# A change to a kernel

A Trainium2 kernel in raw Bass. Each change is traced through the code before it is run; then its result is given, and at the end why.

## The inputs

From the reference program:

~~~python
D_MODEL = 1024
BATCH = 1
SEQ = 512
DEPTH = 2
D_MIX = D_MODEL
D_SGU = D_MIX // 2
SGU_GROUPS = 4
SGU_GROUP_DIM = D_SGU // SGU_GROUPS
CHUNK = 128
D_ATTN = D_MIX - D_SGU
N_HEADS = 4
HEAD_DIM = D_ATTN // N_HEADS // 2
V_HEAD_DIM = 2 * HEAD_DIM
ROT_DIM = HEAD_DIM // 4
ROPE_THETA = 500000.0
Q_BLOCK = 128
D_FF = 2816
CONV_WIDTH = 3
EPS = 1e-6
D_IN = 2 * D_SGU + 3 * D_ATTN
_first_inputs = first_inputs
_narrow_inputs = first_inputs
DEPTH_2 = 1
D_RNN = D_MODEL // 2
RNN_BLOCKS = 8
RNN_BLOCK = D_RNN // RNN_BLOCKS
CONV_WIDTH_2 = 4
LRU_C = 8.0
N_HEADS_2 = 8
HEAD_DIM_2 = 64
N_KV = 2
REP = N_HEADS_2 // N_KV
D_ATT = N_HEADS_2 * HEAD_DIM_2
CMP_LEN = 32
CMP_STRIDE = 16
CMP_HIDDEN = 256
SLC_BLOCK = 64
SLC_TOPK = 16
WINDOW = 512
Q_BLOCK_2 = 64
D_FF_2 = 4 * D_MODEL
NEG = -1e30
FORCED = 1e4
_drawn_inputs = setup_inputs
def setup_inputs(seed=0):
    out = dict(first_inputs(seed))
    for name, value in second_inputs(seed + 1).items():
        if name != "x":
            out[name + "_2"] = value
    return out
def setup_inputs(seed=0):
    import zlib
    import numpy as np
    out = dict(_drawn_inputs(seed))
    spreads = {}
    factors = {'ada_b_2': 4.934,
     'conv_b_2': 7.848,
     'lru_ba_2': 64.0,
     'lru_bx_2': 24.291,
     'cmp_pos_k_2': 8.0,
     'cmp_pos_v_2': 3.628,
     'norm_rnn_out_2': 4.921,
     'norm_att_out_2': 4.714,
     'post_norm_mix_2': 3.405,
     'pre_norm_mlp_2': 3.27,
     'post_norm_mlp_2': 3.619}
    for name, (base, spread) in spreads.items():
        noise = np.random.default_rng([zlib.crc32(name.encode()), seed]).standard_normal(out[name].shape)
        drawn = base * np.exp(spread * noise) if base else spread * noise
        out[name] = __import__('jax').numpy.asarray(drawn.astype(out[name].dtype))
    for name, factor in factors.items():
        out[name] = (out[name] * factor).astype(out[name].dtype)
    return out
~~~

## The kernel

This version passes the check below. Parts that the changes do not touch are left out, as marked.

~~~python
from contextlib import ExitStack
import numpy as np
import concourse.bass as bass
from concourse import mybir
F32 = mybir.dt.float32
F32R = mybir.dt.float32r
I32 = mybir.dt.int32
ALU = mybir.AluOpType
ACT = mybir.ActivationFunctionType
AX = mybir.AxisListType
P = 128
S = 512
NT = S // P
D = 1024
DT = D // P
DEPTH = 2
HALF = D // 2
HT = HALF // P
HEADS = 4
FF = 2816
FG = FF // 256
# ... lines 22 to 27 left out
NCMP = (S - CMP_LEN) // CMP_STRIDE + 1
ROT = 16
THETA = 500000.0
LRU_C = 8.0
# ... lines 32 to 34 left out
LAMBDA_INIT = [0.8 - 0.6 * float(np.exp(-0.3 * l)) for l in range(DEPTH)]
ROWS0 = {}
_n = 0
for _name, _k in (("attn_norm", DEPTH * DT), ("ffn_norm", DEPTH * DT), ("final_norm", DT), ("sgu_v_norm", DEPTH * HT),
                  ("subln_gain", DEPTH), ("pre_norm_mix_2", DT), ("post_norm_mix_2", DT), ("pre_norm_mlp_2", DT),
                  ("post_norm_mlp_2", DT), ("conv_b_2", HT), ("conv_w_2", TAPS2 * HT), ("lru_ba_2", HT),
                  ("lru_bx_2", HT), ("lru_lambda_2", HT), ("norm_rnn_out_2", HT), ("norm_att_out_2", HT)):
    ROWS0[_name] = (_n, _k)
# ... lines 43 to 48 stand in the diff
ATT_STEPS = 16 + 7
LOWEST = -3.0e38
ROUND = 12582912.0
TWO_PI = (2 * float(np.pi), 6.28125, 0.0019350051879882812, float(2 * np.pi - 6.28125 - 0.0019350051879882812))
PI_BELOW = 3.1415925
def constants():
    ident = np.eye(P, dtype=np.float32)
    half = ROT // 2
# ... lines 57 to 71 left out
    return np.concatenate([ident, rot.T, causal, alibi, alibi_c, invf, seen], axis=1)
C_ID, C_ROT, C_CAUSAL, C_ALIBI = 0, P, 2 * P, 2 * P + S
C_ALIBIC = C_ALIBI + S
C_INVF = C_ALIBIC + NT * NCMP
C_SEEN = C_INVF + 1
NCONST = C_SEEN + 1
class Stripe:
    def __init__(self, kind, quarters, g0):
        self.kind, self.quarters, self.g0 = kind, quarters, g0
def plan():
    order, g = {}, 0
    def add(name, kind, quarters):
        nonlocal g
# ... lines 85 to 92 stand in the diff
        add(("out", l, 0), "F", 4)
        add(("out", l, 1), "F", 4)
# ... lines 95 to 139 left out
    def take(self, key, bank, quarter=None, counted=True):
        self.use[key] = (bank, self.n[bank], self.f[bank], quarter)
        self.n[bank] += 1
        if quarter is None and counted:
            self.f[bank] += 1
# ... lines 145 to 154 left out
NU = len(UNITS)
PV_BEFORE = [sum(1 for x in UNITS[:v] if x[1] != "c") for v in range(NU + 1)]
# ... lines 157 to 169 stand in the diff
        norm(("attn", l))
# ... lines 171 to 177 stand in the diff
            for t in range(4):
                b.take(("rope", name, l, t), 4 + t % 2)
# ... lines 180 to 195 left out
        norm(("ffn", l))
        b.ffn[l] = list(b.n)
# ... lines 198 to 203 stand in the diff
        for t in range(4):
            b.take((name, t), t, st[name,].g0 + t)
# ... lines 206 to 243 left out
    def add(e, k):
        nonlocal sq
        out[e] = (len(out), sq, k)
        sq += k
# ... lines 248 to 266 left out
def build(nc, a):
    STR = plan()
    BK = bank_plan(STR)
    NRM = norm_plan()
    SPL = split_plan()
    stripes = list(STR.values())
    by_quarter = [(st, q) for st in stripes for q in range(st.quarters)]
    with ExitStack() as ctx:
        def sb(name, shape, dt=F32, where=ctx):
            return where.enter_context(nc.sbuf_tensor(name, shape, dt))
        def sem(name):
            return ctx.enter_context(nc.semaphore(name))
        raw = [sb(f"raw{i}", [P, 4096]) for i in range(2)]
# ... lines 280 to 284 left out
        zb = sb("zb", [P, 4096])
        zc = sb("zc", [P, 2048])
        zd = sb("zd", [P, 3328])
        tb = sb("tb", [P, 3, S])
        sq = sb("sq", [P, 2, S])
        rt = sb("rt", [P, S])
        rstd = sb("rstd", [P, S])
        const = sb("const", [P, NCONST])
# ... lines 293 to 299 stand in the diff
        cw2 = [sb(f"cw2_{i}", [P, 2, P]) for i in range(2)]
        with ExitStack() as part:
# ... lines 302 to 304 left out
        with ExitStack() as part:
            zy = sb("zy", [P, 4096], F32, part)
# ... lines 307 to 309 left out
        ps = [ctx.enter_context(nc.psum_tensor(f"ps{i}", [P, S], F32)) for i in range(8)]
        full = [sem(f"full{i}") for i in range(8)]
        free = [sem(f"free{i}") for i in range(8)]
# ... lines 313 to 320 stand in the diff
        c_ready, mod_ready = sem("c_ready"), sem("mod_ready")
        ang_ready, rope_ready = sem("ang_ready"), sem("rope_ready")
        lam_dots, lam_exp, lam_ready = sem("lam_dots"), sem("lam_exp"), sem("lam_ready")
        h_set = sem("h_set")
        sq_ready, sq_used = sem("sq_ready"), sem("sq_used")
        rstd_ready = sem("rstd_ready")
        val_ready, hi_ready, lo_ready = sem("val_ready"), sem("hi_ready"), sem("lo_ready")
        dve_seq = sem("dve_seq")
        act_seq = sem("act_seq")
        vss_ready, vroot_ready, vn_ready, qk_ready = (sem("vss_ready"), sem("vroot_ready"), sem("vn_ready"),
                                                      sem("qk_ready"))
        max_ready, exp_ready, probs_ready, pv_done, o_ready = (sem("max_ready"), sem("exp_ready"), sem("probs_ready"),
                                                               sem("pv_done"), sem("o_ready"))
        conv_begun, conv_tap, silu_done, par_ready = (sem("conv_begun"), sem("conv_tap"), sem("silu_done"),
                                                      sem("par_ready"))
# ... lines 336 to 338 left out
        sp_abs, sp_ready = sem("sp_abs"), sem("sp_ready")
        bias_ready, y_zero, y_out, y_sent = sem("bias_ready"), sem("y_zero"), sem("y_out"), sem("y_sent")
        def filled(e, key):
            b, _, f, quarter = BK[key]
            if quarter is None:
                e.wait_ge(full[b], f + 1)
            else:
                e.wait_ge(quarter_done, quarter + 1)
            return ps[b]
        def emptied(e, key):
            b, n = BK[key][:2]
            e.wait_ge(free[b], n + 1)
        def freed(key):
            return free[BK[key][0]]
        def tiles(buf, k=4):
            return buf.rearrange("p (t s) -> p t s", t=k)
        ident = const[:, C_ID:C_ID + P]
# ... lines 356 to 359 left out
        xin = tiles(za[:, :])
        rows = [zb[:, i * P:(i + 1) * P] for i in range(6)]
        sguw = tiles(zb[:, 1024:2048], 8)
        lamv = tiles(zb[:, 2048:2560], 8)
        lamp = tiles(zb[:, 2560:2816], 4)
# ... lines 365 to 367 left out
        cosT, sinT = zd[:, 0:512], zd[:, 512:1024]
        wsT = tiles(zd[:, 1024:2048], 8)
        sgub = tiles(zd[:, 2048:3072], 8)
        scores = [zy[:, i * 1024:(i + 1) * 1024].rearrange("p (m s) -> p m s", m=2) for i in range(2)]
# ... lines 372 to 377 stand in the diff
            return cols[:, 0, c:c + k]
        nmx, lsum, rec = small[:, 0:4], small[:, 4:8], small[:, 8:12]
        vss = small[:, 12:28]
        lamd, lame, lamneg, subg = small[:, 28:32], small[:, 32:36], small[:, 36:38], small[:, 38:40]
        eps, zero1 = small[:, 40:41], small[:, 41:42]
        mxs = small[:, 44:48]
        mod = more[:, 0:ADA_T]
        gs1, gs2, pg1, pg2 = (more[:, 48 + 8 * i:56 + 8 * i] for i in range(4))
        csilu = more[:, 80:88]
        spt = more[:, 88:116]
# ... lines 388 to 406 left out
        def landed_value(st):
            return 32 * (st.index // 2 + 1)
        block = ctx.enter_context(nc.Block())
        @block.sync
        def _(sp):
            def room(name):
# ... lines 413 to 423 stand in the diff
                    sp.dma_start(dst, src).then_inc(landed[slot], 16)
            def load_f(name, w):
                slot = room(name)
                r = raw[slot][:, 0:DT * w.shape[1]].rearrange("p (k c) -> p k c", k=DT)
                v = w.rearrange("(k p) c -> p k c", p=P)
                two(slot, [(r[:, 0:4], v[:, 0:4]), (r[:, 4:8], v[:, 4:8])])
            def load_up(slot, l, j):
                r = raw[slot][:, :].rearrange("p (h k c) -> p h k c", h=2, k=DT)
                v = a["w_up"][l].rearrange("(k p) c -> p k c", p=P)
                two(slot, [(r[:, i], v[:, :, bass.ds(j * 256 + i * FF, 256)]) for i in range(2)])
# ... lines 434 to 457 stand in the diff
                load_f((name,), w2[:, j * 512:(j + 1) * 512])
            load_f(("kw",), w2[:, 2048:2328])
# ... lines 460 to 492 left out
        def _(pool):
# ... lines 494 to 500 left out
            def lo(g, value, used):
# ... lines 502 to 505 left out
                pool.tensor_tensor(split_quarter(st.kind, w_lo, g % 4, q), raw_quarter(st.kind, raw[st.index % 2], q),
                                   split_quarter(st.kind, w_hi.bitcast(F32), g % 4, q), ALU.subtract)\
                    .then_inc(wlo_ready, 1)
# ... lines 509 to 517 left out
                lo(g, g + 1, g - 3)
# ... lines 519 to 526 stand in the diff
                    v = v.rearrange("(r p) -> r p", p=P)
                elif len(v.shape) == 2:
# ... lines 529 to 560 stand in the diff
                if q == 0:
                    act.wait_ge(landed[st.index % 2], landed_at)
                if used is not None:
                    act.wait_ge(quarter_done, used)
                act.activation(split_quarter(st.kind, w_hi, g % 4, q), raw_quarter(st.kind, raw[st.index % 2], q),
                               ACT.Copy).then_inc(whi_ready, 1)
# ... lines 567 to 578 left out
            def root(e, width):
# ... lines 580 to 584 left out
                act.activation(rt[:, :], ps[b][:, :], ACT.Sqrt, bias=eps, scale=1.0 / width).then_inc(free[b], 1)
            def split_hi(k, src, dst):
                act.wait_ge(val_ready, k + 1)
                act.activation(dst, src, ACT.Copy).then_inc(hi_ready, 1)
            def split_tiles(name, count, at):
                for f in range(count):
# ... lines 591 to 609 stand in the diff
                    squares(("attn", l), lambda f: h[:, f, :], lambda f: (free[f], BK["x", f][1] + 1))
# ... lines 611 to 615 left out
                for t in range(4):
                    ensure(g0 + t + 1 + LOOK)
# ... lines 618 to 628 stand in the diff
                        act.activation((qT, kT)[j][:, t, :], filled(act, (name, l, t))[:, :], ACT.Copy,
                                       scale=0.125 if j == 0 else 1.0).then_inc(freed((name, l, t)), 1)
                ensure(g0 + 20 + LOOK)
                for t in range(NT):
                    act.activation(va[:, t, :], filled(act, ("va", l, t))[:, :], ACT.Copy)\
                        .then_inc(freed(("va", l, t)), 1)
# ... lines 635 to 837 left out
        def _(dve):
            chain = [0]
            def link(ins):
                chain[0] += 1
                ins.then_inc(dve_seq, 1)
                dve.wait_ge(dve_seq, chain[0])
# ... lines 844 to 851 left out
            def norm_split(e, name, count, src, gain, at, shift=None):
# ... lines 853 to 856 left out
                for f in range(count):
                    k = SPL[name] + f
                    t = tb[:, k % 3, :]
                    if k >= 3:
                        dve.wait_ge(lo_ready, k - 2)
                    ins = dve.scalar_tensor_tensor(t, src(f), gain(f), rstd[:, :], ALU.mult, ALU.mult)
                    if shift is not None:
                        link(ins)
                        ins = dve.tensor_scalar(t, t, shift(f), None, ALU.add)
                    ins.then_inc(val_ready, 1)
# ... lines 867 to 944 stand in the diff
                        emptied(dve, ("x", f))
                else:
# ... lines 947 to 952 stand in the diff
                    dve.tensor_reduce(vss[:, 4 * t:4 * t + 4], tiles(tb[:, t % 3, :]), AX.X, ALU.add)\
# ... lines 954 to 956 left out
                link(dve.reciprocal(vss, vss))
                for t in range(NT):
# ... lines 959 to 964 stand in the diff
                        x_ = (qT, kT)[j][:, t, :]
# ... lines 966 to 968 left out
                        dve.tensor_tensor(tb[:, n % 3, :], filled(dve, ("rope", name, l, t))[:, :], sinT, ALU.mult)\
                            .then_inc(freed(("rope", name, l, t)), 1)
# ... lines 971 to 973 left out
                        dve.tensor_tensor(x_, x_, tb[:, n % 3, :], ALU.add).then_inc(qk_ready, 1)
                dve.wait_ge(sgub_in, 16)
# ... lines 976 to 1000 left out
                            dve.tensor_tensor_reduce(scores[n % 2][:, m, 0:w], filled(dve, ("S", l, n, m))[:, 0:w],
                                                     causal[:, S - w:S], 1.0, LOWEST, ALU.add, ALU.max,
                                                     mxs[:, c:c + 1]).then_inc(freed(("S", l, n, m)), 1)
# ... lines 1004 to 1036 left out
                for m in range(DT):
                    dve.tensor_tensor(h[:, m, :], h[:, m, :], filled(dve, ("out", l, m))[:, :], ALU.add)\
                        .then_inc(freed(("out", l, m)), 1)
                for m in range(4, DT):
                    emptied(dve, ("out", l, m))
# ... lines 1042 to 1049 stand in the diff
                            cv = (l * FG + j) * 4 + t + 1
                            dve.wait_ge(conv_begun, cv)
                            dve.scalar_tensor_tensor(rb[t][:, 1:S], ps[t][:, 0:S - 1], cpar[:, 4 * t + 1:4 * t + 2],
                                                     rb[t][:, 1:S], ALU.mult, ALU.add).then_inc(conv_tap, 1)
                            dve.wait_ge(conv_tap, cv)
                            dve.scalar_tensor_tensor(rb[t][:, 2:S], ps[t][:, 0:S - 2], cpar[:, 4 * t:4 * t + 1],
                                                     rb[t][:, 2:S], ALU.mult, ALU.add).then_inc(free[t], 1)
                        dve.wait_ge(free[2 * i + 1], n0[2 * i + 1] + j + 1)
                        dve.wait_ge(silu_done, (l * FG + j) * 2 + i + 1)
                        dve.tensor_tensor(rb[2 * i], rb[2 * i], rb[2 * i + 1], ALU.mult).then_inc(val_ready, 1)
# ... lines 1060 to 1078 stand in the diff
            norm_rstd(("final",))
# ... lines 1080 to 1085 stand in the diff
            for t in range(HT):
                dve.wait_ge(xr_begun, t + 1)
                b = filled(dve, ("x_rnn", t))
                for back in (1, 2, 3):
                    ins = dve.scalar_tensor_tensor(xc[:, t, back:S], b[:, 0:S - back],
# ... lines 1091 to 1094 left out
                ins.then_inc(freed(("x_rnn", t)), 1)
# ... lines 1096 to 1223 left out
        def _(pe):
            def bank(key):
                b, n = BK[key][:2]
                if n:
                    pe.wait_ge(free[b], n)
                return ps[b]
# ... lines 1230 to 1264 left out
            def tokens_narrow(key, g, width):
                wh, wl = quarter(g)
                out = bank(key)
                for t in range(NT):
                    for k in range(DT):
                        last = product(out[:, t * width:(t + 1) * width], n_hi[:, k, t * P:(t + 1) * P],
                                       n_lo[:, k, t * P:(t + 1) * P], wh[:, k * width:(k + 1) * width],
# ... lines 1272 to 1315 stand in the diff
                        tokens([("va", l, t) for t in range(NT)], STR["va", l].g0)
                    for t in range(4):
                        emptied(pe, (name, l, t))
                        out = bank(("rope", name, l, t))
                        pe.matmul(out[:, :], rotT, (qT, kT)[j][:, t, :], start=True, stop=True)\
                            .then_inc(full[BK["rope", name, l, t][0]], 1)
# ... lines 1322 to 1375 left out
                def down(g, j, turn, kn, split):
                    pe.wait_ge(lo_ready, split + kn * j + kn)
                    for q in range(4):
                        pe.wait_ge(whi_ready, g + q + 1 + turn)
                        pe.wait_ge(wlo_ready, g + q + 1 + turn)
# ... lines 1381 to 1388 left out
                gq = STR["up", l, 1].g0
                up(STR["up", l, 0].g0, 0, SPL["ffn", l])
                with pe.Fori(1, FG) as j:
# ... lines 1392 to 1397 stand in the diff
                features([(name, t) for t in range(4)], STR[name,].g0, SPL["mix2",] if name == "g_rnn" else None)
            features([("kvs", t) for t in range(3)], STR["kvs",].g0)
# ... lines 1400 to 1403 left out
            pe.wait_ge(blk_in, 16 * 4)
# ... lines 1405 to 1524 left out
~~~

## The check

Each version is built for the chip and then run in the instruction-level simulator with its race detector on. The run must end, and the outputs must be finite and agree with the reference within bounds. A version can fail by a data race, a semaphore race, a deadlock, NaN or inf, wrong values, a read of memory that it has not written, or a refusal by the build. The simulator fills memory that was never written with NaN and refuses most reads of bytes that still belong to an earlier tile. The race detector takes semaphore waits and drains, with what follows from them, as order. Queue order serves between TensorE's matmuls and transposes, except in the row-tile case below; on another engine it does not order a compute instruction's write after an earlier compute instruction's read, whatever the distance. It also counts as data races, when nothing orders them, two engines on one PSUM bank and 32-partition quadrant, reads included; two matmuls from different row tiles of one tiling mode into one bank and quadrant; and two Pool instructions in which different Q7 cores both read or both write the same 16 partitions, the cores being counted from each operand's start partition. A wait on an engine's compute instruction covers its earlier compute instructions. Most reads of SBUF or PSUM bytes last written under another tensor's name are refused, padding included.

## Change 1, to the kernel above

~~~diff
--- before.py
+++ after.py
@@ -43,6 +43,7 @@
     _n += _k
 NROWS0 = _n
 ADA_T = 6 * DT
+ADA_W = ADA_T * P // 2
 FT = 2 * FF // P
 POS_ROW = ADA_T + DT
 NROWS = [NROWS0, POS_ROW + 32] + [2 * FT] * 4
@@ -85,8 +86,6 @@
         order[name] = Stripe(kind, quarters, g)
         order[name].index = len(order) - 1
         g += quarters
-    for j in range(ADA_T // 4):
-        add(("ada", j), "F", 0)
     for l in range(DEPTH):
         for name, kind in (("u", "F"), ("vs", "T"), ("q", "F"), ("k", "F"), ("va", "T")):
             add((name, l), kind, 4)
@@ -157,13 +156,9 @@
 def bank_plan(st):
     b = Banks()
     b.ffn = {}
-    b.take("cols0", 0)
-    b.take("cols1", 1)
-    for l in range(DEPTH):
-        b.take(("wsT", l), 2 + l)
-    b.take("ada", 4)
     for f in range(DT):
         b.take(("x", f), f)
+    b.take("cols0", 0)
     def norm(e):
         b.take(("norm", e), 7, counted=False)
     for l in range(DEPTH):
@@ -171,7 +166,12 @@
         for t in range(4):
             b.take(("u", l, t), t, st["u", l].g0 + t)
         for t in range(NT):
-            b.take(("vs", l, t), 3 + t if t else 3, st["vs", l].g0 + 3)
+            b.take(("vs", l, t), 3 + t, st["vs", l].g0 + 3)
+        if l == 0:
+            b.take("cols1", 0)
+            b.take("cols2", 1)
+            for m in range(DEPTH):
+                b.take(("wsT", m), 2 + m)
         for name in ("q", "k"):
             for t in range(4):
                 b.take((name, l, t), t, st[name, l].g0 + t)
@@ -198,6 +198,7 @@
         for t in range(4):
             b.n[t] += FG
             b.n[4 + t] += 2 * FG
+        b.take(("ada", l), 0)
     norm(("final",))
     norm(("mix2",))
     for name in ("g_rnn", "x_rnn", "q2"):
@@ -293,7 +294,7 @@
         ones = sb("ones", [P, P])
         cols = sb("cols", [P, 6, P])
         par = sb("par", [P, DEPTH, FG * 16])
-        cpar = sb("cpar", [P, 16])
+        cpar = sb("cpar", [P, 17])
         small = sb("small", [P, 48])
         more = sb("more", [P, 144])
         blkw = sb("blkw", [P, 2, HT, P])
@@ -313,8 +314,9 @@
         landed = [sem(f"landed{i}") for i in range(2)]
         whi_ready, wlo_ready = sem("whi_ready"), sem("wlo_ready")
         quarter_done = sem("quarter_done")
-        ada_used = sem("ada_used")
-        consts_in, rows_in, x_in, pos_in = sem("consts_in"), sem("rows_in"), sem("x_in"), sem("pos_in")
+        ada_in, ada_used = sem("ada_in"), sem("ada_used")
+        consts_in, x_in, pos_in = sem("consts_in"), sem("x_in"), sem("pos_in")
+        gains_in, rows_in = sem("gains_in"), sem("rows_in")
         lam_in, sguw_in, sgub_in, cw2_in = sem("lam_in"), sem("sguw_in"), sem("sgub_in"), sem("cw2_in")
         ones_set, sgu_masked = sem("ones_set"), sem("sgu_masked")
         blk_zero, blk_in = sem("blk_zero"), sem("blk_in")
@@ -372,6 +374,7 @@
         probs = [zy[:, 2048 + i * 512:2560 + i * 512] for i in range(2)]
         pT = [zy[:, 3072 + i * 512:3584 + i * 512] for i in range(2)]
         scores2 = [zy[:, i * 512:(i + 1) * 512] for i in range(4)]
+        ada_w, ada_sum = zb[:, 0:ADA_W], zy[:, 0:ADA_W]
         pTc = zd[:, 2752:3264]
         def col(name, i=0, k=1):
             c = ROWS0[name][0] + i
@@ -413,11 +416,8 @@
                 i = STR[name].index
                 if i >= 2:
                     old = stripes[i - 2]
-                    if old.quarters:
-                        sp.wait_ge(whi_ready, old.g0 + old.quarters)
-                        sp.wait_ge(wlo_ready, old.g0 + old.quarters)
-                    else:
-                        sp.wait_ge(ada_used, i - 1)
+                    sp.wait_ge(whi_ready, old.g0 + old.quarters)
+                    sp.wait_ge(wlo_ready, old.g0 + old.quarters)
                 return i % 2
             def two(slot, pairs):
                 for dst, src in pairs:
@@ -434,24 +434,57 @@
             def load_down(slot, l, j):
                 two(slot, [(raw[slot][:, k * D:(k + 1) * D], a["w_down"][l][bass.ds(j * 256 + k * P, P), :])
                            for k in range(2)])
-            for j in range(ADA_T // 4):
-                load_f(("ada", j), a["ada_w_2"][0][:, j * 512:(j + 1) * 512])
+            def late_loads():
+                def row(tile, at, src, k):
+                    sp.dma_start(rows[tile][at:at + k, :], src).then_inc(rows_in, 16)
+                sp.dma_start(sguw, a["sgu_w_spatial"].rearrange("l g p q -> p (l g) q")).then_inc(sguw_in, 16)
+                sp.dma_start(zd[:, 2048:3072],
+                             a["sgu_b_spatial"].rearrange("l g p -> (l g p)").partition_broadcast(P))\
+                    .then_inc(sgub_in, 16)
+                row(1, 0, a["ada_b_2"].rearrange("l (r p) -> (l r) p", p=P), ADA_T)
+                row(1, ADA_T, a["c_2"].rearrange("l (r p) -> (l r) p", p=P), DT)
+                for j, name in enumerate(("cmp_pos_k_2", "cmp_pos_v_2")):
+                    row(1, POS_ROW + 16 * j, a[name].rearrange("l (j e) d -> (l j) (e d)", e=2), 16)
+                for l in range(DEPTH):
+                    for j in range(3):
+                        row(2 + 2 * l + j // 2, FT * (j % 2), a["conv_w"][l, j, :].rearrange("(r p) -> r p", p=P), FT)
+                    row(3 + 2 * l, FT, a["conv_b"][l, :].rearrange("(r p) -> r p", p=P), FT)
+                for j, name in enumerate(("cmp_w2_k_2", "cmp_w2_v_2")):
+                    for dup in range(2):
+                        sp.dma_start(cw2[j][:, :, 64 * dup:64 * dup + 64],
+                                     a[name][0].rearrange("(m p) d -> p m d", p=P)).then_inc(cw2_in, 16)
+                sp.wait_ge(blk_zero, 1)
+                for j, name in enumerate(("lru_wa_2", "lru_wx_2")):
+                    for e in range(2):
+                        sp.dma_start(blkw[64 * e:64 * e + 64, j, :, 64 * e:64 * e + 64],
+                                     a[name][0].rearrange("(t e) i j -> e i t j", e=2)[e]).then_inc(blk_in, 16)
+            def load_ada(l, k):
+                sp.dma_start(ada_w, a["ada_w_2"][0][bass.ds(k * P, P), l * ADA_W:(l + 1) * ADA_W]).then_inc(ada_in, 16)
+            sp.dma_start(xin, a["x"].rearrange("b (t p) c -> p (b t) c", p=P)).then_inc(x_in, 16)
             for l in range(DEPTH):
                 for j, name in enumerate(("u", "vs", "q", "k", "va")):
                     load_f((name, l), a["w_in"][l][:, j * 512:(j + 1) * 512])
+                    if l == 0 and j == 1:
+                        late_loads()
                 for j in range(2):
                     load_f(("out", l, j), a["w_out"][l][:, j * 512:(j + 1) * 512])
                 load_up(room(("up", l, 0)), l, 0)
+                sp.wait_ge(lo_ready, SPL["sub", l] + HEADS)
+                load_ada(l, 0)
                 load_up(room(("up", l, 1)), l, 1)
                 load_down(room(("down", l, 0)), l, 0)
                 g0 = STR["up", l, 2].g0
-                with sp.Fori(2, FG) as j:
-                    sp.wait_ge(whi_ready, g0 - 4 + (j - 2) * 8)
-                    sp.wait_ge(wlo_ready, g0 - 4 + (j - 2) * 8)
-                    load_up(STR["up", l, 2].index % 2, l, j)
-                    sp.wait_ge(whi_ready, g0 + (j - 2) * 8)
-                    sp.wait_ge(wlo_ready, g0 + (j - 2) * 8)
-                    load_down(STR["down", l, 1].index % 2, l, j - 1)
+                for first, end in ((2, DT + 1), (DT + 1, FG)):
+                    with sp.Fori(first, end) as j:
+                        sp.wait_ge(whi_ready, g0 - 4 + (j - 2) * 8)
+                        sp.wait_ge(wlo_ready, g0 - 4 + (j - 2) * 8)
+                        load_up(STR["up", l, 2].index % 2, l, j)
+                        sp.wait_ge(whi_ready, g0 + (j - 2) * 8)
+                        sp.wait_ge(wlo_ready, g0 + (j - 2) * 8)
+                        load_down(STR["down", l, 1].index % 2, l, j - 1)
+                        if first == 2:
+                            sp.wait_ge(ada_used, DT * l + j - 1)
+                            load_ada(l, j - 1)
                 load_down(room(("down", l, FG - 1)), l, FG - 1)
             w2 = a["w_in_2"][0]
             for j, name in enumerate(("g_rnn", "x_rnn", "q2", "kvs")):
@@ -519,8 +552,6 @@
         @block.scalar
         def _(act):
             act.dma_start(const[:, :], a["consts"]).then_inc(consts_in, 16)
-            def row(tile, at, src, k):
-                act.dma_start(rows[tile][at:at + k, :], src).then_inc(rows_in, 16)
             for name, (at, k) in ROWS0.items():
                 v = a[name]
                 if len(v.shape) == 1:
@@ -529,32 +560,11 @@
                     v = v.rearrange("l (r p) -> (l r) p", p=P)
                 else:
                     v = v.rearrange("l w (r p) -> (l w r) p", p=P)
-                row(0, at, v, k)
-            row(1, 0, a["ada_b_2"].rearrange("l (r p) -> (l r) p", p=P), ADA_T)
-            row(1, ADA_T, a["c_2"].rearrange("l (r p) -> (l r) p", p=P), DT)
-            for j, name in enumerate(("cmp_pos_k_2", "cmp_pos_v_2")):
-                row(1, POS_ROW + 16 * j, a[name].rearrange("l (j e) d -> (l j) (e d)", e=2), 16)
-            for l in range(DEPTH):
-                for j in range(3):
-                    row(2 + 2 * l + j // 2, FT * (j % 2), a["conv_w"][l, j, :].rearrange("(r p) -> r p", p=P), FT)
-                row(3 + 2 * l, FT, a["conv_b"][l, :].rearrange("(r p) -> r p", p=P), FT)
-            act.dma_start(sguw, a["sgu_w_spatial"].rearrange("l g p q -> p (l g) q")).then_inc(sguw_in, 16)
-            act.dma_start(xin, a["x"].rearrange("b (t p) c -> p (b t) c", p=P)).then_inc(x_in, 16)
+                act.dma_start(rows[0][at:at + k, :], v).then_inc(gains_in, 16)
             act.dma_start(zc[:, 0:S].bitcast(I32), a["positions"][0, :].partition_broadcast(P)).then_inc(pos_in, 16)
             for j, name in enumerate(("lambda_q1", "lambda_k1", "lambda_q2", "lambda_k2")):
                 for l in range(DEPTH):
                     act.dma_start(lamv[:, 2 * j + l, :], a[name][l, :].partition_broadcast(P)).then_inc(lam_in, 16)
-            act.dma_start(zd[:, 2048:3072], a["sgu_b_spatial"].rearrange("l g p -> (l g p)").partition_broadcast(P))\
-                .then_inc(sgub_in, 16)
-            for j, name in enumerate(("cmp_w2_k_2", "cmp_w2_v_2")):
-                for dup in range(2):
-                    act.dma_start(cw2[j][:, :, 64 * dup:64 * dup + 64],
-                                  a[name][0].rearrange("(m p) d -> p m d", p=P)).then_inc(cw2_in, 16)
-            act.wait_ge(blk_zero, 1)
-            for j, name in enumerate(("lru_wa_2", "lru_wx_2")):
-                for e in range(2):
-                    act.dma_start(blkw[64 * e:64 * e + 64, j, :, 64 * e:64 * e + 64],
-                                  a[name][0].rearrange("(t e) i j -> e i t j", e=2)[e]).then_inc(blk_in, 16)
             ahead = [0]
             def hi(g, landed_at, used):
                 st, q = by_quarter[g]
@@ -591,19 +601,15 @@
                     k = SPL[name] + f
                     split_hi(k, tb[:, k % 3, :], n_hi[:, at + f, :])
             act.wait_ge(ones_set, 3)
-            emptied(act, "cols0")
-            act.activation(csilu, cols[:, 1, ADA_T:ADA_T + DT], ACT.Silu).then_inc(c_ready, 1)
-            act.wait_ge(lam_dots, 1)
-            act.activation(lame, lamd, ACT.Exp).then_inc(lam_exp, 1)
-            act.activation(spt[:, 0:4], col("lru_lambda_2", 0, HT), ACT.Abs).then_inc(act_seq, 1)
-            act.wait_ge(act_seq, 1)
-            act.activation(spt[:, 4:8], spt[:, 0:4], ACT.Exp, scale=-1.0).then_inc(sp_abs, 1)
-            act.wait_ge(ang_ready, 1)
-            act.activation(sinT, zc[:, 1024:1536], ACT.Sin).then_inc(rope_ready, 1)
-            act.activation(cosT, zc[:, 1536:2048], ACT.Sin).then_inc(rope_ready, 1)
-            for l in range(DEPTH):
-                emptied(act, ("wsT", l))
-            emptied(act, "cols1")
+            def tables():
+                act.wait_ge(ang_ready, 1)
+                act.activation(sinT, zc[:, 1024:1536], ACT.Sin).then_inc(rope_ready, 1)
+                act.activation(cosT, zc[:, 1536:2048], ACT.Sin).then_inc(rope_ready, 1)
+                act.wait_ge(lam_dots, 1)
+                act.activation(lame, lamd, ACT.Exp).then_inc(lam_exp, 1)
+                act.activation(spt[:, 0:4], col("lru_lambda_2", 0, HT), ACT.Abs).then_inc(act_seq, 1)
+                act.wait_ge(act_seq, 1)
+                act.activation(spt[:, 4:8], spt[:, 0:4], ACT.Exp, scale=-1.0).then_inc(sp_abs, 1)
             for l in range(DEPTH):
                 g0 = STR["u", l].g0
                 if l == 0:
@@ -618,11 +624,17 @@
                     act.activation(u[:, t, :], filled(act, ("u", l, t))[:, :], ACT.Gelu_apprx_tanh)\
                         .then_inc(freed(("u", l, t)), 1)
                 ensure(g0 + 8 + LOOK)
+                if l == 0:
+                    tables()
                 for t in range(NT):
                     act.activation(vg[:, t, :], filled(act, ("vs", l, t))[:, :], ACT.Gelu_apprx_tanh)\
                         .then_inc(freed(("vs", l, t)), 1)
                 act.wait_ge(vss_ready, 4 * l + 4)
                 act.activation(vss, vss, ACT.Sqrt, bias=eps, scale=1.0 / P).then_inc(vroot_ready, 1)
+                if l == 0:
+                    for key in ("cols1", "cols2", ("wsT", 0), ("wsT", 1)):
+                        emptied(act, key)
+                    act.activation(csilu, cols[:, 1, ADA_T:ADA_T + DT], ACT.Silu).then_inc(c_ready, 1)
                 for j, name in enumerate(("q", "k")):
                     for t in range(4):
                         ensure(g0 + 8 + 4 * j + t + 1 + LOOK)
@@ -867,78 +879,77 @@
                     if f >= 1:
                         lo_(f - 1)
                 lo_(count - 1)
-            for i in range(6):
-                if i in (0, 4):
-                    b = filled(dve, "cols0" if i == 0 else "cols1")
-                last = dve.tensor_copy(cols[:, i, 0:NROWS[i]], b[:, (i % 4) * P:(i % 4) * P + NROWS[i]])
-                if i == 3:
-                    last.then_inc(freed("cols0"), 1)
-                    dve.wait_ge(freed("cols0"), 1)
-                if i == 5:
-                    last.then_inc(freed("cols1"), 1)
-                    dve.wait_ge(freed("cols1"), 1)
-            for l in range(DEPTH):
-                pv_ = par[:, l, :].rearrange("p (g j h c) -> p g j h c", g=FG, j=2, h=2)
-                for c in range(4):
-                    src = cols[:, 2 + 2 * l + c // 2, FT * (c % 2):FT * (c % 2) + FT]\
-                        .rearrange("p (h g j) -> p g j h", h=2, g=FG)
-                    for half in range(2):
-                        last = dve.tensor_copy(pv_[:, :, :, half, c], src[:, :, :, half])
-            last.then_inc(par_ready, 1)
-            dve.wait_ge(lam_in, 16 * 8)
-            for i in range(2):
-                ins = dve.tensor_tensor(lamp[:, 2 * i:2 * i + 2, :], lamv[:, 4 * i:4 * i + 2, :],
-                                        lamv[:, 4 * i + 2:4 * i + 4, :], ALU.mult)
-            link(ins)
-            dve.tensor_reduce(lamd, lamp, AX.X, ALU.add).then_inc(lam_dots, 1)
-            for l in range(DEPTH):
-                dve.tensor_scalar(subg[:, l:l + 1], col("subln_gain", l), 1.0 - LAMBDA_INIT[l], None, ALU.mult)
-            dve.wait_ge(pos_in, 16)
-            dve.wait_ge(consts_in, 16)
-            posf, ang, turn = zc[:, 512:1024], zc[:, 0:512], tb[:, 0, :]
-            link(dve.tensor_copy(posf, zc[:, 0:512].bitcast(I32)))
-            link(dve.tensor_scalar(ang, posf, const[:, C_INVF:C_INVF + 1], None, ALU.mult))
-            for i in range(2):
-                r = zc[:, 1024 + 512 * i:1536 + 512 * i]
-                link(dve.tensor_scalar(turn, ang, 1.0 / TWO_PI[0], 0.25 * i, ALU.mult, ALU.add))
-                link(dve.tensor_scalar(turn, turn, ROUND, None, ALU.add))
-                link(dve.tensor_scalar(turn, turn, ROUND, None, ALU.subtract))
-                for j, part in enumerate(TWO_PI[1:]):
-                    link(dve.scalar_tensor_tensor(r, turn, -part, ang if j == 0 else r, ALU.mult, ALU.add))
-                link(dve.tensor_scalar(r, r, 0.5 * float(np.pi) * i, PI_BELOW, ALU.add, ALU.min))
-                ins = dve.tensor_scalar(r, r, -PI_BELOW, None, ALU.max)
-            ins.then_inc(ang_ready, 1)
-            for l in range(DEPTH):
-                dve.tensor_copy(wsT[:, 4 * l:4 * l + 4, :].rearrange("p m q -> p (m q)"),
-                                filled(dve, ("wsT", l))[:, :]).then_inc(freed(("wsT", l)), 1)
-            dve.wait_ge(lam_exp, 1)
-            link(dve.tensor_tensor(lamneg, lame[:, 2:4], lame[:, 0:2], ALU.subtract))
-            for l in range(DEPTH):
-                last = dve.tensor_scalar(lamneg[:, l:l + 1], lamneg[:, l:l + 1], -LAMBDA_INIT[l], None, ALU.add)
-            link(last)
-            dve.wait_ge(sp_abs, 1)
-            e_, s1, s2, p_, z_ = (spt[:, 4 * i:4 * i + 4] for i in (1, 2, 3, 4, 0))
-            link(dve.tensor_scalar(s1, e_, 2.0, None, ALU.add))
-            link(dve.reciprocal(s1, s1))
-            link(dve.tensor_tensor(s1, s1, e_, ALU.mult))
-            link(dve.tensor_tensor(s2, s1, s1, ALU.mult))
-            link(dve.tensor_scalar(p_, s2, 1.0 / 15, None, ALU.mult))
-            for k in (13, 11, 9, 7, 5, 3):
-                link(dve.scalar_tensor_tensor(p_, p_, 1.0 / k, s2, ALU.add, ALU.mult))
-            link(dve.scalar_tensor_tensor(p_, p_, 1.0, s1, ALU.add, ALU.mult))
-            link(dve.tensor_scalar(z_, col("lru_lambda_2", 0, HT), -1.0, 0.0, ALU.mult, ALU.max))
-            link(dve.scalar_tensor_tensor(p_, p_, 2.0, z_, ALU.mult, ALU.add))
-            dve.tensor_scalar(spt[:, 20:24], p_, -LRU_C, None, ALU.mult)
-            dve.tensor_scalar(spt[:, 24:28], p_, LRU_C, None, ALU.mult).then_inc(sp_ready, 1)
-            link(dve.tensor_tensor(mod, filled(dve, "ada")[:, 0:ADA_T], cols[:, 1, 0:ADA_T], ALU.add))
-            dve.tensor_copy(csilu, csilu).then_inc(freed("ada"), 1)
-            for dst, name, part in ((gs1, "pre_norm_mix_2", 1), (pg1, "post_norm_mix_2", 2),
-                                    (gs2, "pre_norm_mlp_2", 4), (pg2, "post_norm_mlp_2", 5)):
-                last = dve.scalar_tensor_tensor(dst, mod[:, 8 * part:8 * part + 8], 1.0, col(name, 0, DT),
-                                                ALU.add, ALU.mult)
-            link(last)
             for f in range(DT):
                 dve.tensor_copy(h[:, f, :], filled(dve, ("x", f))[:, :]).then_inc(free[f], 1)
+            dve.tensor_copy(cols[:, 0, 0:NROWS0], filled(dve, "cols0")[:, 0:NROWS0]).then_inc(freed("cols0"), 1)
+            emptied(dve, "cols0")
+            def angles():
+                dve.wait_ge(lam_in, 16 * 8)
+                for i in range(2):
+                    ins = dve.tensor_tensor(lamp[:, 2 * i:2 * i + 2, :], lamv[:, 4 * i:4 * i + 2, :],
+                                            lamv[:, 4 * i + 2:4 * i + 4, :], ALU.mult)
+                link(ins)
+                dve.tensor_reduce(lamd, lamp, AX.X, ALU.add).then_inc(lam_dots, 1)
+                for l in range(DEPTH):
+                    dve.tensor_scalar(subg[:, l:l + 1], col("subln_gain", l), 1.0 - LAMBDA_INIT[l], None, ALU.mult)
+                dve.wait_ge(pos_in, 16)
+                dve.wait_ge(consts_in, 16)
+                posf, ang, turn = zc[:, 512:1024], zc[:, 0:512], tb[:, 0, :]
+                link(dve.tensor_copy(posf, zc[:, 0:512].bitcast(I32)))
+                link(dve.tensor_scalar(ang, posf, const[:, C_INVF:C_INVF + 1], None, ALU.mult))
+                for i in range(2):
+                    r = zc[:, 1024 + 512 * i:1536 + 512 * i]
+                    link(dve.tensor_scalar(turn, ang, 1.0 / TWO_PI[0], 0.25 * i, ALU.mult, ALU.add))
+                    link(dve.tensor_scalar(turn, turn, ROUND, None, ALU.add))
+                    link(dve.tensor_scalar(turn, turn, ROUND, None, ALU.subtract))
+                    for j, part in enumerate(TWO_PI[1:]):
+                        link(dve.scalar_tensor_tensor(r, turn, -part, ang if j == 0 else r, ALU.mult, ALU.add))
+                    link(dve.tensor_scalar(r, r, 0.5 * float(np.pi) * i, PI_BELOW, ALU.add, ALU.min))
+                    ins = dve.tensor_scalar(r, r, -PI_BELOW, None, ALU.max)
+                ins.then_inc(ang_ready, 1)
+            def parameters():
+                b = filled(dve, "cols1")
+                for i in range(4):
+                    last = dve.tensor_copy(cols[:, 1 + i, 0:NROWS[1 + i]], b[:, i * P:i * P + NROWS[1 + i]])
+                last.then_inc(freed("cols1"), 1)
+                dve.tensor_copy(cols[:, 5, 0:NROWS[5]], filled(dve, "cols2")[:, 0:NROWS[5]]).then_inc(freed("cols2"), 1)
+                for l in range(DEPTH):
+                    dve.tensor_copy(wsT[:, 4 * l:4 * l + 4, :].rearrange("p m q -> p (m q)"),
+                                    filled(dve, ("wsT", l))[:, :]).then_inc(freed(("wsT", l)), 1)
+                emptied(dve, "cols1")
+                emptied(dve, "cols2")
+                for l in range(DEPTH):
+                    pv_ = par[:, l, :].rearrange("p (g j h c) -> p g j h c", g=FG, j=2, h=2)
+                    for c in range(4):
+                        src = cols[:, 2 + 2 * l + c // 2, FT * (c % 2):FT * (c % 2) + FT]\
+                            .rearrange("p (h g j) -> p g j h", h=2, g=FG)
+                        for half in range(2):
+                            last = dve.tensor_copy(pv_[:, :, :, half, c], src[:, :, :, half])
+                last.then_inc(par_ready, 1)
+                dve.wait_ge(lam_exp, 1)
+                link(dve.tensor_tensor(lamneg, lame[:, 2:4], lame[:, 0:2], ALU.subtract))
+                for l in range(DEPTH):
+                    last = dve.tensor_scalar(lamneg[:, l:l + 1], lamneg[:, l:l + 1], -LAMBDA_INIT[l], None, ALU.add)
+                link(last)
+                dve.wait_ge(sp_abs, 1)
+                e_, s1, s2, p_, z_ = (spt[:, 4 * i:4 * i + 4] for i in (1, 2, 3, 4, 0))
+                link(dve.tensor_scalar(s1, e_, 2.0, None, ALU.add))
+                link(dve.reciprocal(s1, s1))
+                link(dve.tensor_tensor(s1, s1, e_, ALU.mult))
+                link(dve.tensor_tensor(s2, s1, s1, ALU.mult))
+                link(dve.tensor_scalar(p_, s2, 1.0 / 15, None, ALU.mult))
+                for k in (13, 11, 9, 7, 5, 3):
+                    link(dve.scalar_tensor_tensor(p_, p_, 1.0 / k, s2, ALU.add, ALU.mult))
+                link(dve.scalar_tensor_tensor(p_, p_, 1.0, s1, ALU.add, ALU.mult))
+                link(dve.tensor_scalar(z_, col("lru_lambda_2", 0, HT), -1.0, 0.0, ALU.mult, ALU.max))
+                link(dve.scalar_tensor_tensor(p_, p_, 2.0, z_, ALU.mult, ALU.add))
+                dve.tensor_scalar(spt[:, 20:24], p_, -LRU_C, None, ALU.mult)
+                dve.tensor_scalar(spt[:, 24:28], p_, LRU_C, None, ALU.mult).then_inc(sp_ready, 1)
+            def modulation(l):
+                c = slice(l * ADA_T // 2, (l + 1) * ADA_T // 2)
+                dve.tensor_tensor(mod[:, c], filled(dve, ("ada", l))[:, 0:ADA_T // 2], cols[:, 1, c], ALU.add)\
+                    .then_inc(freed(("ada", l)), 1)
+                emptied(dve, ("ada", l))
             for l in range(DEPTH):
                 if l == 0:
                     for f in range(DT):
@@ -947,6 +958,10 @@
                     for f in range(4, DT):
                         dve.wait_ge(*ffn_h(l - 1, f))
                 norm_split(("attn", l), ("attn", l), DT, lambda f: h[:, f, :], lambda f: col("attn_norm", l * DT + f), 0)
+                if l == 0:
+                    angles()
+                else:
+                    modulation(0)
                 for t in range(NT):
                     emptied(dve, ("vs", l, t))
                     link(dve.tensor_tensor(tb[:, t % 3, :], vg[:, t, :], vg[:, t, :], ALU.mult))
@@ -959,6 +974,8 @@
                     last = dve.tensor_tensor(tiles(vg[:, t, :]), tiles(vg[:, t, :]),
                                              vss[:, 4 * t:4 * t + 4].unsqueeze(2).to_broadcast([P, 4, P]), ALU.mult)
                 last.then_inc(vn_ready, 1)
+                if l == 0:
+                    parameters()
                 dve.wait_ge(rope_ready, 2)
                 for j, name in enumerate(("q", "k")):
                     for t in range(4):
@@ -1042,8 +1059,8 @@
                 norm_split(("ffn", l), ("ffn", l), DT, lambda f: h[:, f, :], lambda f: col("ffn_norm", l * DT + f), 0)
                 n0 = BK.ffn[l]
                 gq = STR["up", l, 1].g0
-                def conv_steps(j, first):
-                    dve.tensor_copy(cpar[:, :], par[:, l, bass.ds(j * 16, 16)]).then_inc(par_ready, 1)
+                def conv_steps(j):
+                    dve.tensor_copy(cpar[:, 0:16], par[:, l, bass.ds(j * 16, 16)]).then_inc(par_ready, 1)
                     dve.wait_ge(par_ready, 1 + l * FG + j + 1)
                     for i in range(2):
                         for t in (2 * i, 2 * i + 1):
@@ -1060,19 +1077,33 @@
                 def down_steps(quarter):
                     for m in range(DT):
                         dve.wait_ge(quarter_done, quarter + m // 2 + 1)
-                        if m >= 4:
-                            pass
                         dve.tensor_tensor(h[:, m, :], h[:, m, :], ps[4 + m % 4][:, :], ALU.add)\
                             .then_inc(free[4 + m % 4], 1)
                 def hidden_lo(j):
                     for i in range(2):
                         split_lo(SPL["act", l] + 2 * j + i, rb[2 * i], x_hi.bitcast(F32)[:, i, :], x_lo[:, i, :])
-                conv_steps(0, True)
+                def ada_step(k):
+                    dve.wait_ge(ada_in, 16 * (DT * l + 1) + 16 * k)
+                    if isinstance(k, int):
+                        dve.wait_ge(c_ready, 1)
+                        ins = dve.tensor_scalar(ada_sum, ada_w, csilu[:, k:k + 1], None, ALU.mult)
+                    else:
+                        dve.wait_ge(ada_used, DT * l + k)
+                        ins = dve.scalar_tensor_tensor(ada_sum, ada_w, cpar[:, 16:17], ada_sum, ALU.mult, ALU.add)
+                    ins.then_inc(ada_used, 1)
+                conv_steps(0)
                 hidden_lo(0)
-                with dve.Fori(1, FG) as j:
-                    conv_steps(j, False)
-                    down_steps(gq + 4 + 8 * (j - 1))
-                    hidden_lo(j)
+                ada_step(0)
+                for first, end in ((1, DT), (DT, FG)):
+                    with dve.Fori(first, end) as j:
+                        if first == 1:
+                            dve.wait_ge(ada_used, DT * l + j)
+                            dve.tensor_copy(cpar[:, 16:17], csilu[:, bass.ds(j, 1)])
+                        conv_steps(j)
+                        down_steps(gq + 4 + 8 * (j - 1))
+                        hidden_lo(j)
+                        if first == 1:
+                            ada_step(j)
                 down_steps(gq + 8 * (FG - 1))
             for f in range(4, DT):
                 dve.wait_ge(*ffn_h(DEPTH - 1, f))
@@ -1080,6 +1111,12 @@
             for f in range(DT):
                 dve.scalar_tensor_tensor(h[:, f, :], h[:, f, :], col("final_norm", f), rstd[:, :],
                                          ALU.mult, ALU.mult).then_inc(h_set, 1)
+            modulation(1)
+            for dst, name, part in ((gs1, "pre_norm_mix_2", 1), (pg1, "post_norm_mix_2", 2),
+                                    (gs2, "pre_norm_mlp_2", 4), (pg2, "post_norm_mlp_2", 5)):
+                last = dve.scalar_tensor_tensor(dst, mod[:, 8 * part:8 * part + 8], 1.0, col(name, 0, DT),
+                                                ALU.add, ALU.mult)
+            link(last)
             dve.wait_ge(h_set, DT)
             norm_split(("mix2",), ("mix2",), DT, lambda f: h[:, f, :], lambda f: gs1[:, f:f + 1], 0,
                        lambda f: mod[:, f:f + 1])
@@ -1272,44 +1309,40 @@
                                        wl[:, k * width:(k + 1) * width], k == 0, k == DT - 1)
                 last.then_inc(quarter_done, 1)
             pe.wait_ge(consts_in, 16)
-            pe.wait_ge(rows_in, 16 * (len(ROWS0) + 4 + 4 * DEPTH))
-            for i in range(6):
-                key = "cols0" if i < 4 else "cols1"
-                b = BK[key][0]
-                last = pe.transpose(ps[b][:, (i % 4) * P:(i % 4) * P + NROWS[i]], rows[i][0:NROWS[i], :],
-                                    ident[0:NROWS[i], 0:NROWS[i]])
-                if i in (3, 5):
-                    last.then_inc(full[b], 1)
-            pe.wait_ge(sgu_masked, 1)
-            for l in range(DEPTH):
-                b = BK["wsT", l][0]
-                for g in range(4):
-                    last = pe.transpose(ps[b][:, g * P:(g + 1) * P], sguw[:, 4 * l + g, :], ident)
-                last.then_inc(full[b], 1)
-            pe.wait_ge(c_ready, 1)
-            b = BK["ada"][0]
-            for j in range(ADA_T // 4):
-                st = STR["ada", j]
-                pe.wait_ge(landed[st.index % 2], landed_value(st))
-                w = raw[st.index % 2][:, :].rearrange("p (k c) -> p k c", k=DT)
-                for t in range(4):
-                    for k in range(DT):
-                        last = pe.matmul(ps[b][:, 4 * j + t:4 * j + t + 1], w[:, k, t * P:(t + 1) * P],
-                                         csilu[:, k:k + 1], start=(k == 0), stop=(k == DT - 1))
-                last.then_inc(ada_used, 1)
-            pe.matmul(ps[b][:, ADA_T:ADA_T + 1], ones[:, :], csilu[:, 0:1], start=True, stop=True)\
-                .then_inc(full[b], 1)
             pe.wait_ge(x_in, 16)
             for f in range(DT):
                 out = bank(("x", f))
                 for t in range(NT):
                     last = pe.transpose(out[:, t * P:(t + 1) * P], xin[:, t, f * P:(f + 1) * P], ident)
                 last.then_inc(full[f], 1)
+            pe.wait_ge(gains_in, 16 * len(ROWS0))
+            pe.transpose(bank("cols0")[:, 0:NROWS0], rows[0][0:NROWS0, :], ident[0:NROWS0, 0:NROWS0])\
+                .then_inc(full[BK["cols0"][0]], 1)
             pe.wait_ge(ones_set, 3)
+            def turn_parameters():
+                pe.wait_ge(rows_in, 16 * (4 + 4 * DEPTH))
+                for i in range(1, 6):
+                    key = "cols1" if i < 5 else "cols2"
+                    if i in (1, 5):
+                        bank(key)
+                    b = BK[key][0]
+                    c = (i - 1) % 4 * P
+                    last = pe.transpose(ps[b][:, c:c + NROWS[i]], rows[i][0:NROWS[i], :],
+                                        ident[0:NROWS[i], 0:NROWS[i]])
+                    if i in (4, 5):
+                        last.then_inc(full[b], 1)
+                pe.wait_ge(sgu_masked, 1)
+                for l in range(DEPTH):
+                    out = bank(("wsT", l))
+                    for g in range(4):
+                        last = pe.transpose(out[:, g * P:(g + 1) * P], sguw[:, 4 * l + g, :], ident)
+                    last.then_inc(full[BK["wsT", l][0]], 1)
             for l in range(DEPTH):
                 norm_sum(("attn", l))
                 features([("u", l, t) for t in range(4)], STR["u", l].g0, SPL["attn", l])
                 tokens([("vs", l, t) for t in range(NT)], STR["vs", l].g0)
+                if l == 0:
+                    turn_parameters()
                 for j, name in enumerate(("q", "k")):
                     features([(name, l, t) for t in range(4)], STR[name, l].g0)
                     if j == 1:
@@ -1392,6 +1425,12 @@
                     up(gq, j)
                     down(gq + 4, j - 1, 8 * (j - 1), 2, SPL["act", l])
                 down(gq + 8 * (FG - 1), FG - 1, 0, 2, SPL["act", l])
+                pe.wait_ge(ada_used, DT * (l + 1))
+                out = bank(("ada", l))
+                for t in range(ADA_T // 2):
+                    last = pe.matmul(out[:, t:t + 1], ada_sum[:, t * P:(t + 1) * P], ones[:, 0:1], start=True,
+                                     stop=True)
+                last.then_inc(full[BK["ada", l][0]], 1)
             norm_sum(("final",))
             norm_sum(("mix2",))
             for name in ("g_rnn", "x_rnn", "q2"):
~~~

### Trace

Step 1. Hunks in order.
- `ADA_W` = 48*128//2 = 3072. The "ada" stripes (0 quarters) leave `plan`.
- `bank_plan`: "x" first, "cols0" on bank 0; after layer 0's "vs" come "cols1" (bank 0), "cols2" (1), "wsT" (2, 3); ("ada", l) on bank 0 after each feed-forward.
- `cpar` grows to 17 columns. New semaphores `ada_in`, `gains_in`. `ada_w` is `zb[:, 0:3072]`, `ada_sum` is `zy[:, 0:3072]`.
- SP: `room` loses a branch, `late_loads` and `load_ada` appear, the Fori splits at DT+1.
- - ACT: many DMAs leave; `tables()` and the csilu activation move into layer 0.
- DVE: the preamble becomes `angles`, `parameters`, `modulation`; `ada_step` enters the feed-forward loop.
- PE: x is transposed first, `turn_parameters` follows layer 0's "vs", and 24 matmuls close each feed-forward.

Step 2. Stripe numbering. Twelve stripes with no quarters leave, so every index drops by 12 and every g0 stays. Parity of `index % 2` holds, and `landed_value` = 32*(index//2+1) now starts at 32 for "u" and "vs". Those two have i < 2 and need no `room` wait. Every older stripe now has quarters, so the deleted branch has no caller.

Step 3. Bank 0 at the start. "x",0 takes n=0, f=0; "cols0" takes n=1, f=1. PE's `bank("cols0")` waits `free[0]` >= 1, which DVE's copy of x tile 0 gives. DVE then waits `full[0]` >= 2. The following u tile waits `free[0]` >= 2, given by the cols copy. ROWS0 sums to 122 rows, within 128, and `gains_in` reaches 16*len(ROWS0) from one DMA per name. Consistent.

Step 4. Can PE, ACT and DVE block one another in layer 0? PE runs u, vs, then `turn_parameters`. Row DMAs: 2 + 2 + 2*(3+1) = 12, matching `16 * (4 + 4 * DEPTH)`. Bank 3 for ("wsT", 1) needs vs 0 freed by ACT. ACT frees it after `tables()`, which waits `ang_ready` and `lam_dots`; DVE gives both in `angles()`, before its own vs wait. DVE's `parameters()` waits `lam_exp` and `sp_abs`, already issued by ACT in `tables()`. ACT then waits for the four keys that `parameters()` frees. No cycle.

Step 5. Does `angles()` overwrite a live tb slot? `turn` is `tb[:, 0, :]`; the eight attn tiles end with k=6 in slot 0. The printed tail of `norm_split`, `lo_(f - 1)` and `lo_(count - 1)`, runs on DVE. A DVE write after a DVE read is not ordered by the queue. However, `link(ins)` after the lamp products waits on a later DVE instruction, which covers lo 6 before the first write of `turn`. ACT's reads of tb should be covered by the hi wait inside the lo helper; its body is left out.

Step 6. zc and zb as scratch. The Sin activations read zc[1024:2048]. If vg lies in zc (that line is left out), the gelu of vs would overwrite it on the same engine; `act.wait_ge(act_seq, 1)` on the later Abs covers both Sin reads. If q and k lie in zb, ACT's four `emptied` waits cover the transposes of `rows` and `sguw`, and `lam_dots` covers `lamv` and `lamp`. The new placement suits this layout.

Step 7. Late loads. SP issues sguw, sgub and the rows with no wait, and waits `blk_zero` only before the block weights. If Pool waits for `sguw_in` early, that DMA is already issued. csilu reads cols row 1 after `emptied(act, "cols1")`. `lru_lambda_2` comes from cols row 0, whose copy precedes `lam_dots`. Both are ordered.

Step 8. ada counts on SP and DVE, layer 0. `load_ada(0, 0)` brings `ada_in` to 16; `ada_step(0)` waits 16*(0+1) = 16 and `c_ready`, then sets `ada_used` = 1. SP trip j=2 waits `ada_used` >= 1 and loads k=1; DVE trip j=1 waits `ada_in` >= 32. Middle, SP j=5: waits 4, loads k=4. Last, SP j=8: waits 7, loads k=7; DVE j=7 brings `ada_used` to 8. In layer 1, k=0 waits `ada_in` >= 144 = 16*9. Since SP waits for the step of k=j-2 only after loading up j and down j-1, DVE has what that step needs.

Step 9. Is `cpar[:, 16:17]` written safely? At trip j, `dve.wait_ge(ada_used, DT * l + j)` covers the previous step's read. The copy is followed by `cpar[:, 0:16]` with `par_ready`, and the wait 1 + l*FG + j + 1 covers the earlier copy too. `ada_step` waits `ada_used` >= DT*l+k before reading `ada_sum` again. Both tensors start at partition 0.

Step 10. The closing matmuls. PE waits `ada_used` >= 8(l+1), then `bank(("ada", l))` after FG frees of bank 0. Each matmul contracts 128 partitions of an fp32 slice with `ones[:, 0:1]`, giving column t; each has start=True, which by the Trainium skill's PSUM page clears bits and not data, so neighbouring columns survive. DVE reads 24 columns. Column slice c = 24l to 24l+24 matches the weight half l*3072. Layer 1's u tile waits for `modulation(0)`, and g_rnn for `modulation(1)`; neither of those waits for the later tile.

Step 11. Lifetime of `ada_w`. SP waits `lo_ready` for all of "sub", after attention has finished with q and k. Layer 1's first load follows layer 0's step 7 through the DVE chain into "sub". Layer 1's q writes follow PE's wait on `ada_used`. Early stalls: the wait stands after up 0 is loaded, and "out" is already loaded, so "sub" can finish.

Step 12. Lifetime of `ada_sum`. Layer 0's scores, probs and pT end before "out". Layer 1's scores come after `modulation(0)`, which waits on the matmuls. One question stays open: zy is allocated in a second ExitStack `part`, after another `part` whose tensors (lines 302 to 304) are left out and may share its bytes. Were one of them live in the feed-forward, `ada_sum` would race with it. No printed line shows that.

Step 13. Other removals. `modulation(1)` plus `link(last)` orders mod and gs1 before the mix2 split. The DVE Fori split at DT covers j = 1..7 and 8..10, with `conv_steps` and `down_steps` unchanged in count.

Step 14. Weighing. Every printed count and wait closes. The riskiest new access is `ada_sum` in zy; its accumulation is closed by `dve.wait_ge(ada_used, DT * l + k)` and its final read by `pe.wait_ge(ada_used, DT * (l + 1))`. The unseen aliasing of zy is the remaining doubt. The forecast is a pass.

Verdict before the run: it passes the check (chance of passing: 66 in 100).

### Result

The version passed the check.

## Why change 1 passed

A near version failed with a data race:

~~~text
RaceCondition: Single-core race (core 0)
WRITE(cpar) without proper synchronization with prior op READ(cpar) which is DVE instruction #366, but this WRITE is only synchronized with DVE instructions through #359.
[cut]
~~~

From that version to this one:

~~~diff
--- before.py
+++ after.py
@@ -1098,4 +1098,5 @@
                     with dve.Fori(first, end) as j:
                         if first == 1:
+                            dve.wait_ge(ada_used, DT * l + j)
                             dve.tensor_copy(cpar[:, 16:17], csilu[:, bass.ds(j, 1)])
                         conv_steps(j)
~~~

The riskiest place is column 16 of `cpar`. `ada_step(k)` reads `cpar[:, 16:17]` as a per-partition scalar in trip k. The next trip overwrites it with `dve.tensor_copy(cpar[:, 16:17], csilu[:, bass.ds(j, 1)])`, also on DVE. The rule is in the check's text: on an engine other than TensorE, queue order does not order a compute instruction's write after an earlier compute instruction's read.

`dve.wait_ge(ada_used, DT * l + j)` supplies the order. On entering trip j, steps 0 to j-1 are issued, so the count is complete at DT*l + j only when step j-1 has finished. At j=1 it covers step 0, which reads `csilu` instead; from j=2 it covers a real read of column 16.

The near version lacks just this wait. `ada_step` has its own `ada_used` wait, but that stands after the copy. The message names a write of `cpar` after a DVE read, #366, with order reaching only #359. The pair is likely this copy and the preceding `scalar_tensor_tensor` of `ada_step`. Columns 0 to 15 have the `par_ready` chain and other waits of the passing kernel, and column 16 is new.

On a chip. No chip run of this version is shown, and a pass in the simulator leaves that open.

The trace in hindsight. The forecast was right. Step 9 decided it: it names the `ada_used` wait as cover for the previous step's read, which is the line whose absence failed in the near version. Recounted against the code: 12 stripes removed, 122 gain rows, 12 row DMAs, and `ada_in` at 16, 32 and 144. Steps 5, 6 and 11 rested partly on left-out lines: the lo helpers, and where vg, q and k lie. Step 12's doubt about what shares bytes with zy is settled for the checker by the pass. Step 14 ranked `ada_sum` above `cpar` as the riskiest access; the near run shows `cpar` was at least as fragile.

To carry over. When a loop refills a small scalar column that the same engine read in its previous trip, check that a wait on the semaphore of that read or of a later compute instruction of that engine, or an explicit drain, stands before the refill; a wait later in the trip does not order it for this checker.
